# A change to a kernel

A Trainium2 kernel in raw Bass. Each change is traced through the code before it is run; then its result is given, and at the end why.

## The inputs

From the reference program:

~~~python
D_MODEL = 1024
BATCH = 1
SEQ = 256
DEPTH = 2
CTX_LEN = 256
GRID_W = 64
ROPE_BASE = 10000.0
NORM_EPS = 1e-6
LN_EPS = 1e-5
NEG_INF = -1e30
N_MOD = 9
FFN_RES = 0.5
D_FF = 2816
A_HEADS = 8
A_KV_HEADS = 2
A_HEAD_DIM = 64
A_WINDOW = 128
A_BLOCK = 128
B_CH = 512
B_KERNEL = 31
A_Q_W = A_HEADS * A_HEAD_DIM
A_KV_W = A_KV_HEADS * A_HEAD_DIM
AB_IN_W = A_Q_W + 2 * A_KV_W + 2 * B_CH
AB_OUT_W = A_Q_W + B_CH
C_HEADS = 8
C_Q_LORA = 256
C_KV_LORA = 256
C_NOPE = 128
C_ROPE = 64
C_V = 128
C_BLOCK = 128
kernel_name = "hybrid_prefix_dit_macaron_block"
_drawn_inputs = setup_inputs
def setup_inputs(seed: int = 0) -> dict:
    key = jax.random.key(seed)
    ks = jax.random.split(key, 32)
    f32 = jnp.float32
    n_even = (DEPTH + 1) // 2
    n_odd = DEPTH // 2
    def w(k, shape, fan_in, gain=1.0):
        return jax.random.normal(k, shape, f32) * (gain * fan_in ** -0.5)
    def ones_noise(k, shape):
        return 1.0 + 0.02 * jax.random.normal(k, shape, f32)
    def small(k, shape):
        return 0.02 * jax.random.normal(k, shape, f32)
    return {
        "x": jax.random.normal(ks[0], (BATCH, SEQ, D_MODEL), f32),
        "c": jax.random.normal(ks[1], (BATCH, D_MODEL), f32),
        "ctx": jax.random.normal(ks[2], (BATCH, CTX_LEN, D_MODEL), f32),
        "c_ctx": jax.random.normal(ks[3], (D_MODEL,), f32),
        "w_mod": w(ks[4], (DEPTH, D_MODEL, N_MOD * D_MODEL), D_MODEL, 0.5),
        "b_mod": small(ks[5], (DEPTH, N_MOD * D_MODEL)),
        "g_norm": ones_noise(ks[6], (DEPTH, 3, D_MODEL)),
        "ffn_w_in": w(ks[7], (DEPTH, 2, D_MODEL, 2 * D_FF), D_MODEL),
        "ffn_w_out": w(ks[8], (DEPTH, 2, D_FF, D_MODEL), D_FF),
        "ab_w_in": w(ks[9], (n_even, D_MODEL, AB_IN_W), D_MODEL),
        "a_sink": 0.5 * jax.random.normal(ks[10], (n_even, A_HEADS), f32),
        "b_w_dw": w(ks[11], (n_even, B_KERNEL, B_CH), B_KERNEL),
        "b_b_dw": small(ks[12], (n_even, B_CH)),
        "b_ln_g": ones_noise(ks[13], (n_even, B_CH)),
        "b_ln_b": small(ks[14], (n_even, B_CH)),
        "ab_w_out": w(ks[15], (n_even, AB_OUT_W, D_MODEL), AB_OUT_W),
        "c_w_dq": w(ks[16], (n_odd, D_MODEL, C_Q_LORA), D_MODEL),
        "c_g_q": ones_noise(ks[17], (n_odd, C_Q_LORA)),
        "c_w_uq": w(ks[18], (n_odd, C_Q_LORA, C_HEADS * (C_NOPE + C_ROPE)), C_Q_LORA),
        "c_w_dkv": w(ks[19], (n_odd, D_MODEL, C_KV_LORA + C_ROPE), D_MODEL),
        "c_g_kv": ones_noise(ks[20], (n_odd, C_KV_LORA)),
        "c_w_uk": w(ks[21], (n_odd, C_KV_LORA, C_HEADS * C_NOPE), C_KV_LORA),
        "c_w_uv": w(ks[22], (n_odd, C_KV_LORA, C_HEADS * C_V), C_KV_LORA),
        "c_w_o": w(ks[23], (n_odd, C_HEADS * C_V, D_MODEL), C_HEADS * C_V),
        "g_final": ones_noise(ks[24], (D_MODEL,)),
    }
def setup_inputs(seed=0):
    import zlib
    import numpy as np
    out = dict(_drawn_inputs(seed))
    spreads = {}
    factors = {'b_mod': 2.697,
     'g_norm': 8.0,
     'a_sink': 8.0,
     'b_b_dw': 28.725,
     'b_ln_g': 37.213,
     'b_ln_b': 41.964,
     'c_g_q': 8.0,
     'c_g_kv': 22.354,
     'g_final': 23.341}
    for name, (base, spread) in spreads.items():
        noise = np.random.default_rng([zlib.crc32(name.encode()), seed]).standard_normal(out[name].shape)
        drawn = base * np.exp(spread * noise) if base else spread * noise
        out[name] = __import__('jax').numpy.asarray(drawn.astype(out[name].dtype))
    for name, factor in factors.items():
        out[name] = (out[name] * factor).astype(out[name].dtype)
    return out
~~~

## The kernel

This version passes the check below. Parts that the changes do not touch are left out, as marked.

~~~python
from contextlib import ExitStack
import numpy as np
import concourse.bass as bass
from concourse import mybir
P = 128
D = 1024
DT = D // P
LAT, CTX = 256, 256
TOK = LAT + CTX
D_FF = 2816
GROUPS = (8, 8, 6)
SLAB = 2048
HALF = SLAB // 2
HEADS = 8
A_DIM, A_KV, B_CH, TAPS = 64, 2, 512, 31
CT = B_CH // P
PAD = TAPS // 2
NOPE, ROPE, C_V, LORA = 128, 64, 128, 256
N_MOD = 9
MODT = N_MOD * DT
GRID_W = 64
NORM_EPS, LN_EPS = 1e-6, 1e-5
NEG = -1e30
FFN_SLABS = sum(g + 4 for g in GROUPS)
W_FFN0 = 0
W_AB = W_FFN0 + FFN_SLABS
W_FFN1 = W_AB + 7 + 4
W_FFN2 = W_FFN1 + FFN_SLABS
W_MLA = W_FFN2 + FFN_SLABS
W_FFN3 = W_MLA + 6 + 4
N_SLABS = W_FFN3 + FFN_SLABS
FFN_W = (W_FFN0, W_FFN1, W_FFN2, W_FFN3)
FFN_STEPS = sum(GROUPS)
FFN_OUTS = 4 * len(GROUPS)
B_FFN = (0, FFN_OUTS + 4, 2 * FFN_OUTS + 4, 3 * FFN_OUTS + 8)
B_AB = FFN_OUTS
B_MLA = 3 * FFN_OUTS + 4
MOD_FIRST = 2 * DT
MOD_STEPS = FFN_SLABS - 4
MOD_PHASES = ((0, 1, 2, 3, 4), (0, 1, 2, 3, 4), (1,), ())
NORMS = ("ffn0", "ab", "ln", "ffn1", "ffn2", "mla", "cq", "ckv", "ffn3", "final")
NORM_TILES = {"ffn0": 2 * DT, "ab": 2 * DT, "ln": 4, "ffn1": 2 * DT, "ffn2": 2 * DT, "mla": 2 * DT, "cq": 2, "ckv": 2}
SPLIT = ("ab", "ffn1", "ffn2", "mla")
NORM_BASE, CALL = {}, {}
# ... lines 45 to 49 left out
RES = ("ffn0", "ab", "ffn1", "ffn2", "mla", "ffn3", "final")
SUM_BASE = {}
# ... lines 52 to 55 left out
SUB = {"ffn0": 0, "ab": 1, "ffn1": 2, "ffn2": 3, "mla": 4, "ffn3": 5}
V_G, V_BMOD, V_GF = 0, 48, 48 + 2 * MODT
V_BDW = V_GF + DT
V_LNG = V_BDW + CT
V_LNB = V_LNG + CT
V_GQ = V_LNB + CT
V_GKV = V_GQ + 2
V_SINK = V_GKV + 2
V_WDW = V_SINK + HEADS
N_VEC = V_WDW + CT * TAPS
C_ID, C_MASK, C_COS, C_SIN = 0, P, 3 * P, 3 * P + LAT
C_SEL = C_SIN + LAT
N_CONST = C_SEL + 2
COLT = 32
def build(nc, tokens, cond, cond_cols, vecs, consts, wmod, wstream, out):
    F32, F32R, I32 = mybir.dt.float32, mybir.dt.float32r, mybir.dt.int32
    ALU, ACT, AX = mybir.AluOpType, mybir.ActivationFunctionType, mybir.AxisListType
    ds = bass.ds
    with ExitStack() as ctx:
        def sb(name, shape, dt=F32, where=ctx):
            return where.enter_context(nc.sbuf_tensor(name, shape, dt))
        def sem(name):
            return ctx.enter_context(nc.semaphore(name))
# ... lines 79 to 83 left out
        raw = sb("raw", [P, 2, SLAB])
        w_hi = sb("w_hi", [P, 2, SLAB], F32R)
        w_lo = sb("w_lo", [P, 2, SLAB], F32R)
# ... lines 87 to 142 left out
        LOW, HIGH = slice(0, ROPE), slice(ROPE, 2 * ROPE)
        kr_even, kr_odd = q_lo[:, 6], q_hi[:, 6]
        AB_PT = [(x[:, 4:6], x[:, 6:8]) for x in (a_hi, a_lo)]
        MLA_PT = [(l_hi[:, 0:2], pt_hi1[:]), (l_lo[:, 0:2], pt_lo1[:])]
        ps = [ctx.enter_context(nc.psum_tensor(f"ps{i}", [P, 512], F32)) for i in range(8)]
        OUTB = 4
        S_BANK, PT_BANK, O_BANK, LN_BANK, NORM_BANK = (1, 4, 5), (6, 7), (0, 3), 2, 6
        HALF_BANK = (2, 4)
        MOD_BANK = (4, 5)
# ... lines 152 to 157 left out
        hi_ready = sem("hi_ready")
        lo_ready = sem("lo_ready")
# ... lines 160 to 217 left out
        kr_zeros = sem("kr_zeros")
        stored = sem("stored")
        OWN_TAPS = 12
        CONV_ADDS = 2 * TAPS - 1 - OWN_TAPS
        ADDS_AFTER = (0, 0, 4, 8, 12, 16, 20, 20)
        TAPS_AFTER = (0, 5, 19, 33, 41)
        CONV_OPS = 2 * (TAPS + 1) + OWN_TAPS
        TAPS_PIECE = (18, 5, 0, 0)
        assert TAPS_AFTER[4] + sum(TAPS_PIECE) == 2 * (TAPS + 1)
        CONV_BANK = (4, 5)
        def add_tap(n):
            return (1, n + 1) if n < TAPS - 1 else (3, n - (TAPS - 1) + OWN_TAPS)
        def tap_slot(n):
            return (ss[:, 0], ss[:, 1], tap_buf[:])[n % 3]
        def half(v):
            return slice(v * LAT, (v + 1) * LAT)
        def one_part(hi, lo, i):
            return [(slice(0, P), hi[:, i])], [(slice(0, P), hi[:, i], lo[:, i])]
        AB_PIECES = [(ps[0], *one_part(h_hi, h_lo, 4), ((0, LAT),), (step_done, 1))]
        for t in range(2):
            AB_PIECES.append((ps[2 + t], *one_part(h_hi, h_lo, t), ((0, LAT),), (slab_done, W_AB + 6)))
        AB_PIECES.append((ps[6], *one_part(h_hi, h_lo, 5), (), (step_done, 2)))
        for t in range(2):
            AB_PIECES.append((ps[7 * t], *one_part(h_hi, h_lo, 2 + t), ((0, LAT),), (slab_done, W_AB + 7)))
        AB_EARLY = 4
        MLA_STEPS = [[("kr", 0)], [("q", 0), ("q", 1)], [("q", 2), ("q", 3)], [("q", 4), ("q", 5)]]
# ... lines 244 to 246 left out
        for i in range(len(MLA_STEPS)):
            ends = {1: W_MLA + 3, 3: W_MLA + 4, 7: W_MLA + 5, 11: W_MLA + 6}.get(i)
            if ends is None:
                n_step += 1
# ... lines 251 to 253 left out
        MLA_PIECES, MLA_PIECES_BY = [], []
# ... lines 255 to 274 left out
        N_AB = len(AB_PIECES)
        ROPE_INDEX = {}
        CTX_INDEX = {}
# ... lines 278 to 282 left out
        def units(order):
            found, at = [], 0
            for h, qts in order:
                found.append((h, qts, at))
                at += len(qts)
            return found
        LATE = HEADS // 2
        AB_UNITS = units([(h, qts) for t in range(LATE) for qts in (((0, 0),), ((1, 0),), ((2, LAT), (3, LAT)))
                          for h in (t, t + LATE)])
        MLA_UNITS = units([(h, ((qt, 0),)) for h in range(HEADS) for qt in range(2)])
        AB_PAIRS = len(AB_UNITS) // 2
        LN_UNIT = 16
        def spans(qts):
            n = TOK // len(qts)
            return [(qt, key0, i * n, n) for i, (qt, key0) in enumerate(qts)]
        def pt_unit(buf, e, qts):
            pair = buf[e // 2 % 2].rearrange("p a n -> p (a n)")
            return pair.rearrange("p (k u n) -> p k u n", u=2, n=len(qts) * P)[:, :, e % 2]
        def pt_bank(e, qts):
            return ps[PT_BANK[e % 2]][:].rearrange("p (k n) -> p k n", n=len(qts) * P)
        def ab_out(buf, p):
            c, which = p // 3, p % 3
            n = P if which < 2 else 2 * P
            return [(slice(A_DIM * u, A_DIM * (u + 1)), slice(u * n, (u + 1) * n),
                     buf[A_DIM * u:A_DIM * (u + 1), c, which * P:which * P + n]) for u in range(2)]
        def mla_out(buf, p):
            return [(slice(0, P), slice(0, LAT), buf[:, p, 0:LAT])]
        block = ctx.enter_context(nc.Block())
        @block.sync
        def _(sp):
            def slab(w, slot, wait=None):
                if wait is not None:
                    sp.wait_ge(lo_ready, wait)
                sp.dma_start(raw[:, slot], wstream[ds(w, 1)].rearrange("a p n -> p (a n)")) \
                  .then_inc(raw_loaded[slot], 16)
            def mod_tile(n, slot, wait=None):
                if wait is not None:
                    sp.wait_ge(mod_dots, wait)
                sp.dma_start(mring[:, slot], wmod[ds(n, 1)].rearrange("a p n -> p (a n)")) \
                  .then_inc(mod_loaded[slot], 16)
            sp.dma_start(ccol[:], cond_cols).then_inc(in_cond, 16)
            for n in range(4):
                k = slice(2 * n, 2 * (n + 1))
                sp.dma_start(xT[:, k], tokens[:, k]).then_inc(in_tok[n], 16)
            sp.dma_start(cst[:], consts).then_inc(in_small, 16)
# ... lines 328 to 335 left out
            for j in range(4):
                mod_tile(MOD_FIRST + j, j, MOD_FIRST + j - 3)
            def plain(w0, w2):
                for w in range(w0, w2):
                    slab(w, w % 2, w - 1)
            def both(w0, n0, turns):
                with sp.Fori(0, turns) as i:
                    for j in range(2):
                        for k in range(2):
                            n = i * 4 + (n0 + 2 * j + k)
                            mod_tile(n, 2 * j + k, n - 3)
                        w = i * 2 + (w0 + j)
                        slab(w, (w0 + j) % 2, w - 1)
            both(4, MOD_FIRST + 4, MOD_STEPS // 2 - 1)
            plain(W_FFN0 + 2 + MOD_STEPS, W_FFN1 + 4)
            n0 = MOD_FIRST + 2 * MOD_STEPS
            for j in range(4):
                mod_tile(n0 + j, j, n0 + j - 3)
            both(W_FFN1 + 4, n0 + 4, MOD_STEPS // 2 - 1)
            plain(W_FFN1 + 2 + MOD_STEPS, W_FFN2 + 2 + GROUPS[0])
            n0 += 2 * MOD_STEPS
            for j in range(4):
                mod_tile(n0 + j, j, n0 + j - 3)
            plain(W_FFN2 + 2 + GROUPS[0], W_FFN2 + 4 + GROUPS[0])
            for j in range(2):
                for k in range(2):
                    n = n0 + 4 + 2 * j + k
                    mod_tile(n, 2 * j + k, n - 3)
                plain(W_FFN2 + 4 + GROUPS[0] + j, W_FFN2 + 5 + GROUPS[0] + j)
            w1 = W_FFN2 + 6 + GROUPS[0]
            assert n0 + 8 == 2 * MODT
            assert (w1 - N_SLABS) % 2 == 0
            with sp.Fori(w1, N_SLABS - 1, 2) as w:
                for j in range(2):
                    slab(w + j, (w1 + j) % 2, w + (j - 1))
            for k in range(DT):
                sp.wait_ge(y_ready, k + 1)
                sp.dma_start(out[:, k], spare[:, k * LAT:(k + 1) * LAT]).then_inc(stored, 16)
            sp.wait_ge(stored, 16 * DT)
        @block.gpsimd
        def _(pool):
            pool.memset(ones[:], 1.0).then_inc(gp_const, 1)
            pool.memset(cpad[:], 0.0).then_inc(gp_const, 1)
            pool.memset(ypad[:], 0.0).then_inc(gp_const, 1)
            def split_lo(w, slot):
                pool.wait_ge(hi_ready, w + 1)
                pool.tensor_tensor(w_lo[:, slot], raw[:, slot], w_hi[:, slot].bitcast(F32),
                                   ALU.subtract).then_inc(lo_ready, 1)
            def add_taps(first, last):
                for n in range(first, last):
                    c, tap = add_tap(n)
                    if n == 0:
                        pool.wait_ge(tap_first, 1)
                    if n == TAPS - 1:
                        pool.wait_ge(conv_op, CONV_OPS)
                    pool.wait_ge(tap_prod, n + 1)
                    if n >= 1:
                        pool.wait_ge(tap_add, n)
                    pool.tensor_tensor(conv[:, c], conv[:, c], tap_slot(n), ALU.add).then_inc(tap_add, 1)
            pool.wait_ge(lo_ready, W_AB + 2)
            for c in range(7):
                split_lo(W_AB + 2 + c, (W_AB + c) % 2)
                add_taps(ADDS_AFTER[c], ADDS_AFTER[c + 1])
            add_taps(ADDS_AFTER[7], CONV_ADDS)
            pool.wait_ge(lo_ready, W_MLA + 2)
            pool.memset(kr_even_hi[HIGH].bitcast(F32), 0.0).then_inc(kr_zeros, 1)
            pool.wait_ge(kr_zeros, 1)
            pool.memset(kr_odd_hi[LOW].bitcast(F32), 0.0).then_inc(kr_zeros, 1)
            pool.wait_ge(kr_zeros, 2)
            for w in range(W_MLA + 2, W_MLA + 8):
                split_lo(w, w % 2)
        @block.scalar
        def _(act):
            def split_hi(w, slot, base, i=None):
                value = 16 * (base // 2 + 1)
                act.wait_ge(raw_loaded[slot], value if i is None else i * 16 + value)
                act.activation(w_hi[:, slot], raw[:, slot], ACT.Copy).then_inc(hi_ready, 1)
            def square(name, n, src, dst):
                act.wait_ge(ss_sum, SUM_BASE[name] + n)
                act.activation(dst, src, ACT.Square).then_inc(sq_ready, 1)
            def norm_apply(name, tiles, emit):
                base = NORM_BASE[name]
                for k in range(tiles):
                    act.wait_ge(xn_ready, base + k + 1)
                    if k >= 2:
                        act.wait_ge(normed, base + k - 1)
                    emit(k)
            def modulated(name, v):
                s, base = SUB[name], NORM_BASE[name] + v * DT
                for k in range(DT):
                    act.wait_ge(xn_ready, base + k + 1)
                    act.activation(a_hi[:, k, half(v)], scaled[:, k], ACT.Identity,
                                   bias=shift[:, s, v, k:k + 1]).then_inc(nhi_ready, 1)
            def both_tail(name, w, b):
                for j in range(2):
                    act.wait_ge(slab_done, w + j + 1)
                    split_hi(w + j + 2, (w + j) % 2, w + j + 2)
                    for t in range(2):
                        act.wait_ge(out_free[t], b + j + 3)
                        square(name, 2 * j, xT[:, 2 * j + t], sq[:, t])
                for j in range(2, 4):
                    for t in range(2):
                        act.wait_ge(lat_added, 4 * SPLIT.index(name) + 2 * (j - 2) + t + 1)
                        square(name, 2 * j, xT[:, 2 * j + t, half(0)], sq[:, t, half(0)])
                act.wait_ge(slab_done, w + 3)
                split_hi(w + 4, w % 2, w + 4)
                for t in range(2):
                    act.wait_ge(out_free[t], b + 5)
                    square(name, 4, xT[:, 4 + t, half(1)], sq[:, t, half(1)])
                modulated(name, 0)
# ... lines 446 to 451 left out
            def lat_tail(name, w, b):
                for j in range(4):
                    if j < 3 and w + j + 2 < N_SLABS:
                        act.wait_ge(slab_done, w + j + 1)
                        split_hi(w + j + 2, (w + j) % 2, w + j + 2)
                    for t in range(2):
                        act.wait_ge(out_free[t], b + j + 3)
                        square(name, 2 * j, xT[:, 2 * j + t, half(0)], sq[:, t, half(0)])
                if w + 5 < N_SLABS:
                    act.wait_ge(slab_done, w + 4)
                    split_hi(w + 5, (w + 1) % 2, w + 5)
                    modulated(name, 0)
            def ffn(s, nt, tail):
                w, f, b = FFN_W[s], s * FFN_STEPS, B_FFN[s]
                for g, size in enumerate(GROUPS):
                    with act.Fori(0, size - 1, 2) as i:
                        for j in range(2):
                            act.wait_ge(slab_done, i + (w + j + 1))
                            act.wait_ge(raw_loaded[(w + j) % 2], i * 8 + 16 * ((w + j + 2) // 2 + 1))
                            act.activation(w_hi[:, (w + j) % 2], raw[:, (w + j) % 2],
                                           ACT.Copy).then_inc(hi_ready, 1)
                            act.activation(sil[:, (f + j) % 2, 0:nt], ps[2 * ((f + j) % 2)][:, 0:nt],
                                           ACT.Silu).then_inc(sil_ready, 1)
# ... lines 475 to 481 left out
                    with act.Fori(0, 3, 2) as i:
                        for j in range(2):
                            act.wait_ge(slab_done, i + (w + j + 1))
                            act.wait_ge(raw_loaded[(w + j) % 2], i * 8 + 16 * ((w + j + 2) // 2 + 1))
                            act.activation(w_hi[:, (w + j) % 2], raw[:, (w + j) % 2],
                                           ACT.Copy).then_inc(hi_ready, 1)
                    w, b = w + 4, b + 4
            def pieces(j, piece, base_wait=None):
# ... lines 490 to 555 left out
            def tap_products(first, last):
                for n in range(first, last):
                    c, tap = add_tap(n)
                    if n >= 3:
                        act.wait_ge(tap_add, n - 2)
                    act.activation(tap_slot(n).rearrange("p (v n) -> p v n", v=2), ypad[:, c, :, tap:tap + LAT],
                                   ACT.Copy, scale=vec[:, V_WDW + c * TAPS + tap:V_WDW + c * TAPS + tap + 1]) \
                       .then_inc(tap_prod, 1)
# ... lines 564 to 606 left out
            def ln_emit(k):
                for dst in (full[:, k % 2], a_hi[:, 4 + k]):
                    last = act.activation(dst, xn[:, k % 2], ACT.Silu, bias=vec[:, V_LNB + k:V_LNB + k + 1],
                                          scale=vec[:, V_LNG + k:V_LNG + k + 1])
                last.then_inc(nhi_ready, 1)
# ... lines 612 to 625 left out
            def lora_emit(g, nt, dst):
                def emit(k):
                    gcol = vec[:, g + k:g + k + 1]
                    act.activation(full[:, k % 2, 0:nt], xn[:, k % 2, 0:nt], ACT.Copy, scale=gcol)
                    act.activation(dst(k), xn[:, k % 2, 0:nt], ACT.Copy, scale=gcol).then_inc(nhi_ready, 1)
                return emit
            norm_apply("cq", 2, lora_emit(V_GQ, LAT, lambda k: l_hi[:, 0, k * LAT:(k + 1) * LAT]))
            def step_pieces(first, last):
                for i in range(first, last):
                    for j in range(MLA_PIECES_BY[i - 1] if i else N_AB, MLA_PIECES_BY[i]):
                        pieces(j, MLA_PIECES[j - N_AB])
                    if MLA_SIGNAL[i][0] is slab_done:
                        x = MLA_SIGNAL[i][1] - 1
                        split_hi(x + 2, x % 2, x + 2)
# ... lines 640 to 645 left out
            attention(MLA_UNITS, len(AB_UNITS), False, (NOPE + ROPE) ** -0.5, MLA_PT[0], mla_out)
            lat_tail("ffn3", W_MLA + 6, B_MLA)
            ffn(3, LAT, lambda w, b: lat_tail("final", w, b))
            base = NORM_BASE["final"]
# ... lines 650 to 654 left out
        def _(dve):
            count = [0]
            def link(ins):
                count[0] += 1
                ins.then_inc(chain, 1)
                dve.wait_ge(chain, count[0])
            def mod_dot(slot, value, n):
                dve.wait_ge(mod_loaded[slot], value)
                dve.wait_ge(mod_first, n + 1)
                dve.tensor_tensor_reduce(unread[:], mring[:, slot], cb[:, 0], 1.0, 0.0,
                                         ALU.mult, ALU.add, stage[:, 0, slot:slot + 1]).then_inc(mod_first, 1)
                dve.tensor_tensor_reduce(mring[:, slot], mring[:, slot], cb[:, 1], 1.0, 0.0, ALU.mult, ALU.add,
                                         stage[:, 1, slot:slot + 1]).then_inc(mod_dots, 1)
            def mod_store(n, done):
                dve.wait_ge(mod_dots, done)
                dve.tensor_copy(modc[:, :, ds(n, 4)], stage[:]).then_inc(mod_cols, 4)
                dve.wait_ge(mod_cols, done)
# ... lines 672 to 674 left out
                def summed(dst, c):
                    b = vec[:, V_BMOD + base + c * DT:V_BMOD + base + (c + 1) * DT]
                    return dve.tensor_tensor(dst, modc[:, :, base + c * DT:base + (c + 1) * DT],
                                             b.unsqueeze(1).to_broadcast([P, 2, DT]), ALU.add)
# ... lines 679 to 688 left out
            def add_square(name, n, sq_part, sum_part):
                dve.wait_ge(sq_ready, SUM_BASE[name] + n + 1)
                dve.wait_ge(ss_sum, SUM_BASE[name] + n)
                dve.tensor_tensor(sum_part, sum_part, sq_part, ALU.add).then_inc(ss_sum, 1)
            def first_squares(name, nt):
                dve.wait_ge(sq_ready, SUM_BASE[name] + 2)
                dve.tensor_tensor(ss[:, 0, 0:nt], sq[:, 0, 0:nt], sq[:, 1, 0:nt], ALU.add).then_inc(ss_sum, 2)
            def rsqrt(call, sums, c0, inv_n, eps):
                n = sums.shape[1]
                c = slice(c0, c0 + n)
                dve.wait_ge(colsum, call + 1)
                count[0] += 1
                dve.tensor_scalar(hv[:, c], sums, -0.5 * inv_n, -0.5 * eps, ALU.mult, ALU.add).then_inc(chain, 1)
                link(dve.tensor_scalar(rv[:, c], sums, inv_n, eps, ALU.mult, ALU.add))
                link(dve.tensor_scalar(ri[:, c], rv[:, c].bitcast(I32), -0.5, float(0x5F3759DF), ALU.mult, ALU.add))
                y = ri[:].bitcast(F32)
                for step in range(3):
                    for k in range(c0, c0 + n):
                        last = dve.scalar_tensor_tensor(out=rt[:, k:k + 1], in0=y[:, k:k + 1], scalar=hv[:, k:k + 1],
                                                        in1=y[:, k:k + 1], op0=ALU.mult, op1=ALU.mult)
                    link(last)
                    last = dve.scalar_tensor_tensor(out=ry[:, c], in0=rt[:, c], scalar=1.5, in1=y[:, c],
                                                    op0=ALU.add, op1=ALU.mult)
                    if step < 2:
                        link(last)
                    else:
                        last.then_inc(rstd_ready, 1)
                    y = ry[:]
            def norm_apply(name, bank, tiles, nt, src, dst_hi, dst_lo):
                base = NORM_BASE[name]
                dve.wait_ge(rstd_bc, CALL[name] + 1)
                for k in range(tiles + 1):
                    if k < tiles:
                        dve.tensor_tensor(xn[:, k % 2, 0:nt], src(k), ps[bank][:, 0:nt],
                                          ALU.mult).then_inc(xn_ready, 1)
                    if k >= 1:
                        e = k - 1
                        dve.wait_ge(nhi_ready, base + e + 1)
                        dve.tensor_tensor(dst_lo(e), full[:, e % 2, 0:nt], dst_hi(e).bitcast(F32),
                                          ALU.subtract).then_inc(normed, 1)
            def scale_tiles(name, v, call, rstd):
                s = SUB[name]
                dve.wait_ge(rstd_bc, call + 1)
                for k in range(DT):
                    if v:
                        dve.wait_ge(normed, NORM_BASE[name] + k + 1)
                    dve.scalar_tensor_tensor(out=scaled[:, k], in0=xT[:, k, half(v)], scalar=scale[:, s, v, k:k + 1],
                                             in1=rstd, op0=ALU.mult, op1=ALU.mult).then_inc(xn_ready, 1)
            def low_tiles(name, v):
                s, base = SUB[name], NORM_BASE[name] + v * DT
                for k in range(DT):
                    dve.wait_ge(nhi_ready, base + k + 1)
                    dve.scalar_tensor_tensor(out=a_lo[:, k, half(v)], in0=scaled[:, k], scalar=shift[:, s, v, k:k + 1],
                                             in1=a_hi[:, k, half(v)].bitcast(F32),
                                             op0=ALU.add, op1=ALU.subtract).then_inc(normed, 1)
            def residual(s, m, v, bank):
                c = half(v)
                return dve.scalar_tensor_tensor(out=xT[:, m, c], in0=bank[:, c], scalar=gate[:, s, v, m:m + 1],
                                                in1=xT[:, m, c], op0=ALU.mult, op1=ALU.add)
            def both_tail(s, name, w, b):
                def bank(j, t):
                    return ps[OUTB + 2 * (j % 2) + t]
                for j in range(2):
                    for t in range(2):
                        dve.wait_ge(*((slab_done, w + j + 1) if t else (tile0_done, b + j + 1)))
                        residual(s, 2 * j + t, 0, bank(j, t))
                        residual(s, 2 * j + t, 1, bank(j, t)).then_inc(out_free[t], 1)
                    split_lo(w + j + 2, (w + j) % 2)
                    if j == 0:
                        first_squares(name, TOK)
                    else:
                        for t in range(2):
                            add_square(name, 2 + t, sq[:, t], ss[:, 0])
                for j in range(2, 4):
                    for t in range(2):
                        dve.wait_ge(lat_done, 4 * SPLIT.index(name) + 2 * (j - 2) + t + 1)
                        residual(s, 2 * j + t, 0, bank(j, t)).then_inc(lat_added, 1)
                    for t in range(2):
                        add_square(name, 2 * j + t, sq[:, t, half(0)], ss[:, 0, half(0)])
                dve.wait_ge(tile0_done, b + 3)
                residual(s, 4, 1, bank(2, 0)).then_inc(out_free[0], 1)
                rsqrt(CALL[name], ps[HALF_BANK[0]][:, 0:2], 0, 1.0 / D, NORM_EPS)
                dve.wait_ge(slab_done, w + 3)
                residual(s, 5, 1, bank(2, 1)).then_inc(out_free[1], 1)
                scale_tiles(name, 0, CALL[name], ps[HALF_BANK[0]][:, 0:LAT])
                low_tiles(name, 0)
                for t in range(2):
                    dve.wait_ge(*((slab_done, w + 4) if t else (tile0_done, b + 4)))
                    residual(s, 6 + t, 1, bank(3, t)).then_inc(out_free[t], 1)
                for t in range(2):
                    add_square(name, 8 + t, sq[:, t, half(1)], ss[:, 0, half(1)])
                for t in range(2):
                    add_square(name, 10 + t, ss[:, 1, half(t)], ss[:, 0, half(1)])
                split_lo(w + 4, w % 2)
                split_lo(w + 5, (w + 1) % 2)
                rsqrt(CALL[name] + 1, ps[HALF_BANK[1]][:, 0:2], 2, 1.0 / D, NORM_EPS)
                scale_tiles(name, 1, CALL[name] + 1, ps[HALF_BANK[1]][:, 0:LAT])
                low_tiles(name, 1)
            def lat_tail(s, name, w, b):
                for j in range(4):
                    out_tiles(s, b, w, j, LAT)
                    if j == 0:
                        first_squares(name, LAT)
                    else:
                        for t in range(2):
                            add_square(name, 2 * j + t, sq[:, t, half(0)], ss[:, 0, half(0)])
                    if j < 3 and w + j + 2 < N_SLABS:
                        split_lo(w + j + 2, (w + j) % 2)
                rsqrt(CALL[name], ps[NORM_BANK][:, 0:2], 0, 1.0 / D, NORM_EPS)
                if w + 5 < N_SLABS:
                    scale_tiles(name, 0, CALL[name], ps[NORM_BANK][:, 0:LAT])
                    low_tiles(name, 0)
                    split_lo(w + 5, (w + 1) % 2)
            def out_tiles(s, b, w, j, nt, i=None):
                k = (lambda x: x) if i is None else (lambda x: i + x)
                for t in range(2):
                    dve.wait_ge(*((slab_done, k(w + j + 1)) if t else (tile0_done, k(b + j + 1))))
                    bank = ps[OUTB + 2 * ((b + j) % 2) + t]
                    m = 2 * j + t if i is None else i * 2 + (2 * j + t)
                    for v in range(nt // LAT):
                        c = slice(v * LAT, (v + 1) * LAT)
                        if i is None:
                            x, g = xT[:, m, c], gate[:, s, v, m:m + 1]
                        else:
                            x, g = xT[:, ds(m, 1), c].rearrange("p a n -> p (a n)"), gate[:, s, v, ds(m, 1)]
                        last = dve.scalar_tensor_tensor(out=x, in0=bank[:, c], scalar=g, in1=x,
                                                        op0=ALU.mult, op1=ALU.add)
                    last.then_inc(out_free[t], 1)
            def split_lo(w, slot, i=None):
                dve.wait_ge(hi_ready, w + 1 if i is None else i + (w + 1))
                dve.tensor_tensor(w_lo[:, slot], raw[:, slot], w_hi[:, slot].bitcast(F32),
                                  ALU.subtract).then_inc(lo_ready, 1)
            def ffn(s, nt, tail, n0=0, finals=()):
                mods = MOD_PHASES[s]
                if s == 0:
                    dve.wait_ge(cond_ready, 2)
                sub = (0, 2, 3, 5)[s]
                w, f, b = FFN_W[s], s * FFN_STEPS, B_FFN[s]
                dve.wait_ge(lo_ready, w + 2)
                phase = 0
                for g, size in enumerate(GROUPS):
                    with dve.Fori(0, size - 1, 2) as i:
                        for j in range(2):
                            slot = (f + j) % 2
                            if phase in mods:
                                mod_dot(2 * j, i * 8 + 16 * (n0 // 4 + 1), i * 2 + (n0 + 2 * j))
                            split_lo(w + j + 2, (w + j) % 2, i)
                            dve.wait_ge(sil_ready, i + (f + j + 1))
                            dve.tensor_tensor(prod[:, slot, 0:nt], sil[:, slot, 0:nt], ps[2 * slot + 1][:, 0:nt],
# ... lines 838 to 842 left out
                            lo = h_lo[:, ds(i + j, 1), 0:nt].rearrange("p a n -> p (a n)")
                            dve.tensor_tensor(lo, prod[:, slot, 0:nt], hi, ALU.subtract).then_inc(hid_ready, 1)
                        if phase in mods:
                            mod_store(i * 2 + n0, i * 2 + (n0 + 4))
# ... lines 847 to 856 left out
                    with dve.Fori(0, 3, 2) as i:
                        for j in range(2):
                            out_tiles(sub, b, w, j, nt, i)
                            split_lo(w + j + 2, (w + j) % 2, i)
                            if phase in mods:
                                mod_dot(2 * j, i * 8 + 16 * (n0 // 4 + 1), i * 2 + (n0 + 2 * j))
# ... lines 863 to 871 left out
            def rotate(src, dst):
                sw, t1, t2 = sq[:, 0, 0:LAT], sq[:, 0, LAT:TOK], sq[:, 1, 0:LAT]
                dve.stream_shuffle(sw, src, [(i + 16) % 32 for i in range(32)])
                link(dve.tensor_tensor(t1, src, cos, ALU.mult))
                link(dve.tensor_tensor(t2, sw, sin, ALU.mult))
                return dve.tensor_tensor(dst, t1, t2, ALU.add)
            def pieces(j, piece):
# ... lines 879 to 894 left out
                for rows, hi, lo in los:
                    last = dve.tensor_tensor(lo, whole[rows], hi.bitcast(F32), ALU.subtract)
                last.then_inc(piece_lo, 1)
            def tap_view(x):
                return x.rearrange("p (v n) -> p v n", v=2)
            def tap_operands(c, tap):
                return ypad[:, c, :, tap:tap + LAT], vec[:, V_WDW + c * TAPS + tap:V_WDW + c * TAPS + tap + 1]
# ... lines 902 to 923 left out
            def last_tile_taps(first, last):
                c, sums = 3, tap_view(ps[LN_BANK][:])
                for tap in range(first, last):
                    x, col = tap_operands(c, tap)
                    if tap == 0:
                        ins = dve.tensor_scalar(sums, x, col, vec[:, V_BDW + c:V_BDW + c + 1], ALU.mult, ALU.add)
                    else:
                        dve.wait_ge(conv_op, 2 * (TAPS + 1) + tap)
                        ins = dve.scalar_tensor_tensor(out=tap_view(conv[:, c]) if tap == OWN_TAPS - 1 else sums, in0=x,
                                                       scalar=col, in1=sums, op0=ALU.mult, op1=ALU.add)
                    ins.then_inc(conv_op, 1)
            def attention(units, u0, sink, factor, pt_hi_buf, pt_lo_buf, out_to, beside=None):
                for i in range(len(units) + 6):
                    if i < len(units):
                        h, qts, at = units[i]
                        b = slice(at, at + len(qts))
                        dve.wait_ge(scores_done, u0 + i + 1)
                        link(dve.tensor_reduce(smax[:, b], ps[S_BANK[i % 3]][:].rearrange("p (b n) -> p b n", b=len(qts)),
# ... lines 942 to 965 left out
                    if 3 <= i < len(units) + 3:
# ... lines 967 to 969 left out
                        dve.tensor_tensor(pt_unit(pt_lo_buf, e, qts), pt_bank(e, qts),
                                          pt_unit(pt_hi_buf, e, qts).bitcast(F32), ALU.subtract).then_inc(pt_lo, 1)
                    if i >= 7 and i % 2:
                        p = (i - 7) // 2
# ... lines 974 to 999 left out
            def first_low(k):
                for v in range(2):
                    n = 2 * k + v
                    dve.wait_ge(nhi_ready, n + 1)
                    dve.scalar_tensor_tensor(out=a_lo[:, k, half(v)], in0=scaled[:, n % 8],
                                             scalar=shift[:, 0, v, k:k + 1], in1=a_hi[:, k, half(v)].bitcast(F32),
                                             op0=ALU.add, op1=ALU.subtract).then_inc(normed, 1)
            rsqrt(CALL["ffn0"], ps[NORM_BANK][:, 0:4], 0, 1.0 / D, NORM_EPS)
            dve.wait_ge(in_small, 32)
# ... lines 1009 to 1063 left out
            norm_apply("ln", LN_BANK, CT, TOK, lambda k: conv[:, k], lambda k: a_hi[:, 4 + k], lambda k: a_lo[:, 4 + k])
            dve.wait_ge(lo_ready, W_AB + 9)
            both_tail(1, "ffn1", W_AB + 7, B_AB)
            n0 = ffn(1, TOK, lambda s, w, b: both_tail(s, "ffn2", w, b), n0, ((), (1, 0), (1, 1)))
# ... lines 1068 to 1086 left out
            attention(MLA_UNITS, len(AB_UNITS), False, (NOPE + ROPE) ** -0.5, *MLA_PT, mla_out)
            dve.wait_ge(lo_ready, W_MLA + 8)
            lat_tail(4, "ffn3", W_MLA + 6, B_MLA)
            ffn(3, LAT, lambda s, w, b: lat_tail(s, "final", w, b))
# ... lines 1091 to 1097 left out
        def _(pe):
            def passes(dst, lhs_hi, lhs_lo, rhs_hi, rhs_lo, start, stop):
                pe.matmul(dst, lhs_lo, rhs_hi, start=start, stop=False, skip_group_check=True)
                pe.matmul(dst, lhs_hi, rhs_lo, start=False, stop=False, skip_group_check=True)
                return pe.matmul(dst, lhs_hi, rhs_hi, start=False, stop=stop, skip_group_check=True)
            def weights(slot, c0, n=P):
                return w_hi[:, slot, c0:c0 + n], w_lo[:, slot, c0:c0 + n]
            def two_tiles(slot, banks, nt):
                for k in range(DT):
                    for t in range(2):
                        last = passes(ps[banks[t]][:, 0:nt], *weights(slot, t * HALF + k * P),
                                      a_hi[:, k, 0:nt], a_lo[:, k, 0:nt], k == 0, k == DT - 1)
                return last
# ... lines 1111 to 1124 left out
            def head(name, w):
                pe.wait_ge(hi_ready, w + 1)
                sweep(name, w, (0, 1), 0, 0)
                sweep(name, w, (0, 1), 0, 1)
                pe.wait_ge(hi_ready, w + 2)
                sweep(name, w + 1, (2, 3), 0, 0)
                if name in SPLIT:
                    half_colsum(name, 1)
                sweep(name, w + 1, (2, 3), 0, 1)
                pe.wait_ge(lo_ready, w + 1)
                last = sweep(name, w, (0, 1), 0, 2)
                if name in ("mla", "ffn3"):
                    last.then_inc(slab_done, 1)
                if name in SPLIT:
                    token_spread(CALL[name] + 1, HALF_BANK[1], 2, 2)
                pe.wait_ge(lo_ready, w + 2)
                last = sweep(name, w + 1, (2, 3), 0, 2)
                if name == "ffn3":
# ... lines 1143 to 1153 left out
            def token_colsum(bank, sums, nt):
                for c in range(nt // P):
                    last = pe.matmul(ps[bank][:, c:c + 1], sums[:, c * P:(c + 1) * P], ones[:, 0:1],
                                     start=True, stop=True)
                last.then_inc(colsum, 1)
            def half_colsum(name, v):
                pe.wait_ge(ss_sum, SUM_BASE[name] + 8 + 4 * v)
                token_colsum(HALF_BANK[v], ss[:, 0, half(v)], LAT)
            def token_spread(call, bank, c0, n):
                pe.wait_ge(rstd_ready, call + 1)
                for c in range(n):
                    last = pe.matmul(ps[bank][:, c * P:(c + 1) * P], ry[:, c0 + c:c0 + c + 1].to_broadcast([P, P]), ident,
                                     start=True, stop=True)
                last.then_inc(rstd_bc, 1)
            def lat_norm(name):
                pe.wait_ge(ss_sum, SUM_BASE[name] + 8)
                token_colsum(NORM_BANK, ss[:, 0], LAT)
                token_spread(CALL[name], NORM_BANK, 0, 2)
            def out_slab(b, slot, j, kt, hi, lo, nt, w, i=None, waits=None):
                k0 = (lambda x: x) if i is None else (lambda x: i + x)
                pe.wait_ge(lo_ready, k0(w + j + 1))
                for t in range(2):
                    pe.wait_ge(out_free[t], k0(b + j + 1))
                def product(t, k):
                    return passes(ps[OUTB + 2 * ((b + j) % 2) + t][:, 0:nt], *weights(slot, (t * kt + k) * P),
                                  hi[:, k, 0:nt], lo[:, k, 0:nt], k == 0, k == kt - 1)
# ... lines 1180 to 1192 left out
            def both_tail(name, b, w, kt, hi, lo, inputs):
                for j in range(2):
                    out_slab(b, (w + j) % 2, j, kt, hi, lo, TOK, w, None, inputs if j == 0 else None)
                def product(v, j, t):
                    c = half(v)
                    if v:
                        pe.wait_ge(lat_added, 4 * SPLIT.index(name) + 2 * (j - 2) + t + 1)
                    for k in range(kt):
                        last = passes(ps[OUTB + 2 * (j % 2) + t][:, c], *weights((w + j) % 2, (t * kt + k) * P),
                                      hi[:, k, c], lo[:, k, c], k == 0, k == kt - 1)
                    return last
                for j in range(2, 4):
                    pe.wait_ge(lo_ready, w + j + 1)
                    for t in range(2):
                        pe.wait_ge(out_free[t], b + j + 1)
# ... lines 1208 to 1214 left out
            def ffn(s, name, nt, tail):
                w, f, b = FFN_W[s], s * FFN_STEPS, B_FFN[s]
                for g, size in enumerate(GROUPS):
# ... lines 1218 to 1220 left out
                    with pe.Fori(0 if g else 2, size - 1, 2) as i:
                        for j in range(2):
                            p, slot = (f + j) % 2, (w + j) % 2
                            pe.wait_ge(hi_ready, i + (w + j + 1))
                            pe.wait_ge(pair_free, i + (f + j + 1))
                            for t in range(2):
                                bank = ps[2 * p + t][:, 0:nt]
                                for k in range(DT):
# ... lines 1229 to 1231 left out
                                    pe.matmul(bank, hi, a_lo[:, k, 0:nt], start=False, stop=False,
                                              skip_group_check=True)
                            pe.wait_ge(lo_ready, i + (w + j + 1))
                            for t in range(2):
                                bank = ps[2 * p + t][:, 0:nt]
# ... lines 1237 to 1242 left out
                    def hidden(k, f=f, size=size):
                        if k >= size - 4:
                            pe.wait_ge(hid_ready, f - size + k + 1)
# ... lines 1246 to 1252 left out
            def ffn_tail(name):
                return lambda w, b, size, inputs: both_tail(name, b, w, size, h_hi, h_lo, inputs)
# ... lines 1255 to 1302 left out
            def mod_chunk(m):
                if m >= 2:
                    pe.wait_ge(mod_cols, 2 * m - 2)
                for h in range(2):
                    n = 2 * m + h
                    pe.wait_ge(mod_loaded[n % 4], 16 * (n // 4 + 1))
                    for j in range(4):
                        last = pe.matmul(ps[MOD_BANK[m % 2]][COLT * j:COLT * (j + 1), 0:2 * P], cpad[:, 4 * h + j],
                                         mring[:, n % 4, j * 2 * P:(j + 1) * 2 * P], start=h == 0, stop=h == 1,
                                         skip_group_check=True)
                    last.then_inc(mod_dots, 1)
            def turn_chunk(m):
                pe.wait_ge(mod_rows, m + 1)
                for s in range(2):
                    c = (m % 2) * LAT + s * P
                    last = pe.matmul(ps[MOD_BANK[m % 2]][:, LAT + 2 * s:LAT + 2 * s + 2], mod_rows_sb[:, c:c + P],
                                     cst[:, C_SEL:C_SEL + 2], start=True, stop=True)
                last.then_inc(mod_turned, 1)
            def first_products(w, k):
                if k == 0:
                    pe.wait_ge(hi_ready, w + 1)
                pe.wait_ge(nhi_ready, 2 * k + 2)
                for part in range(3):
                    if part == 1:
                        pe.wait_ge(normed, 2 * k + 2)
                    if part == 2 and k == 0:
                        pe.wait_ge(lo_ready, w + 1)
                    lhs, rhs = (w_lo if part == 2 else w_hi), (a_lo if part == 1 else a_hi)
                    for t in range(2):
# ... lines 1332 to 1359 left out
            for c in range(2, CT):
                pe.wait_ge(lo_ready, w + c + 1)
                pe.wait_ge(glu_done, c - 1)
                two_tiles((w + c) % 2, (2 * (c % 2), 2 * (c % 2) + 1), TOK).then_inc(slab_done, 1)
            pe.wait_ge(lo_ready, w + 5)
            pe.wait_ge(glu_done, 3)
            for t in range(2):
# ... lines 1367 to 1369 left out
                last.then_inc(slab_done if t else step_done, 1)
            pe.wait_ge(lo_ready, w + 6)
            pe.wait_ge(glu_done, 4)
            two_tiles((w + 5) % 2, (2, 3), TOK).then_inc(slab_done, 1)
# ... lines 1374 to 1376 left out
            last.then_inc(step_done, 1)
            pe.wait_ge(lo_ready, w + 7)
            pe.wait_ge(piece_lo, 1)
            two_tiles((w + 6) % 2, (0, 7), TOK).then_inc(slab_done, 1)
            pe.wait_ge(piece_lo, 3)
            def ab_chunks(h, qt, k0):
                r = slice(A_DIM * (h // 4), A_DIM * (h // 4 + 1))
                hi, lo = [x[r, h % 4, qt * P:(qt + 1) * P] for x in (h_hi, h_lo)]
                k_hi, k_lo = h_hi[r, 4, k0:TOK], h_lo[r, 4, k0:TOK]
                return [(lo, k_hi), (hi, k_lo), (hi, k_hi)]
            def ab_v(h, kt):
                return h_hi[:, 5, kt * P:(kt + 1) * P], h_lo[:, 5, kt * P:(kt + 1) * P]
            def ab_beside(i):
                if i == 2:
                    pe.wait_ge(piece_lo, AB_EARLY)
                if i == 3:
                    pe.wait_ge(piece_lo, N_AB)
                if i == LN_UNIT + 1:
                    pe.wait_ge(ln_sum, 1)
                    pe.matmul(ps[LN_BANK][:], ones[:], ss[:, 0], start=True, stop=True).then_inc(ln_mean, 1)
                if i == LN_UNIT + 6:
                    pe.wait_ge(stat_add, 2)
                    token_colsum(LN_BANK, ss[:, 0], TOK)
            attention(AB_UNITS, 0, ab_chunks, True, ab_v, AB_PT, ab_beside)
            token_spread(CALL["ln"], LN_BANK, 0, 4)
            def ab_inputs(k):
                if k < 4:
                    pe.wait_ge(ot_lo, 3 * (k + 1))
                else:
                    pe.wait_ge(normed, NORM_BASE["ln"] + k - 3)
# ... lines 1407 to 1412 left out
            token_colsum(NORM_BANK, ss[:, 0], LAT)
            pe.wait_ge(lo_ready, w + 3)
            pe.wait_ge(lat_copy, 2)
            slot = (w + 2) % 2
# ... lines 1417 to 1424 left out
            def queries(i, slot, c0):
                for t in range(4):
                    for k in range(2):
                        c = k * LAT
                        last = passes(ps[2 * (i % 3) + t // 2][:, (t % 2) * LAT:(t % 2 + 1) * LAT],
                                      *weights(slot, c0 + (2 * t + k) * P), l_hi[:, 0, c:c + LAT],
                                      l_lo[:, 0, c:c + LAT], k == 0, k == 1)
                return last
            def step(i, emit):
                if i >= 3:
                    pe.wait_ge(piece_lo, MLA_PIECES_BY[i - 3])
                emit().then_inc(MLA_SIGNAL[i][0], 1)
            step(1, lambda: queries(1, slot, HALF))
            token_spread(CALL["ckv"], NORM_BANK + 1, 0, 4)
            pe.wait_ge(lo_ready, w + 4)
            step(2, lambda: queries(2, (w + 3) % 2, 0))
            step(3, lambda: queries(3, (w + 3) % 2, HALF))
            pe.wait_ge(normed, NORM_BASE["ckv"] + 2)
            pe.wait_ge(lo_ready, w + 5)
            def nope_keys(i):
                def emit():
                    for t in range(2):
                        m = 2 * (i - 4) + t
                        for k in range(2):
                            last = passes(ps[2 * (i % 3) + t][:], *weights((w + 4) % 2, (2 * m + k) * P),
                                          l_hi[:, 1 + k], l_lo[:, 1 + k], k == 0, k == 1)
                    return last
                return emit
            def values(i):
                def emit():
                    kt = i - 8
                    for t in range(2):
                        for k in range(2):
                            last = passes(ps[2 * (i % 3) + t][:], l_hi[:, 1 + k, kt * P:(kt + 1) * P],
                                          l_lo[:, 1 + k, kt * P:(kt + 1) * P],
                                          *weights((w + 5) % 2, k * D + t * 512, 512), k == 0, k == 1)
                    return last
                return emit
            for i in range(4, 8):
                step(i, nope_keys(i))
            pe.wait_ge(lo_ready, w + 6)
            for i in range(8, 12):
                step(i, values(i))
            pe.wait_ge(piece_lo, N_AB + len(MLA_PIECES))
            pe.wait_ge(kr_zeros, 2)
            def mla_chunks(h, qt, k0):
                n, c = h // 2, (h % 2) * LAT + qt * P
                hi, lo = q_hi[:, n, c:c + P], q_lo[:, n, c:c + P]
                tile = h // 2
                rn, rc = 4 + tile // 2, (tile % 2) * LAT + qt * P
                both, k_both, k_hi = (q_lo, kr_odd, kr_odd_hi) if h % 2 else (q_hi, kr_even, kr_even_hi)
                both = both[:, rn, rc:rc + P]
                return [(lo, a_hi[:, h]), (hi, a_lo[:, h]), (hi, a_hi[:, h]), (both, k_both), (both, k_hi[:])]
            def mla_v(h, kt):
                n, c = 2 * kt + h // 4, (h % 4) * C_V
                return h_hi[:, n, c:c + C_V], h_lo[:, n, c:c + C_V]
# ... lines 1481 to 1485 left out
            def last_tail(w, b, size, inputs):
                for j in range(4):
                    out_slab(b, (w + j) % 2, j, size, h_hi, h_lo, LAT, w, None, inputs if j == 0 else None)
            ffn(3, "ffn3", LAT, last_tail)
            lat_norm("final")
def _tiles(w, rows, width):
    k, m = w.shape
    return w.reshape(rows, P, m // width, width).transpose(2, 1, 0, 3)
# ... lines 1494 to 1497 left out
    slabs, at = [], 0
# ... lines 1499 to 1506 left out
def _pairs(w, rows):
    t = _tiles(w, rows, P)
    return t.reshape(t.shape[0] // 2, 2, P, rows * P).transpose(0, 2, 1, 3).reshape(-1, P, 2 * rows * P)
# ... lines 1510 to 1531 left out
def _columns(a):
    return a.reshape(-1, P).T
def _constants():
# ... lines 1535 to 1543 left out
    sign = np.tile(np.concatenate([-np.ones(half // 2), np.ones(half // 2)]), 2)
    cos, sin = np.cos(ang).T, (np.sin(ang) * sign).T
    sel = np.tile(np.eye(COLT)[:, 0:2], (P // COLT, 1))
    c = np.concatenate([np.eye(P), mask0, mask1, np.tile(cos, (2, 1)), np.tile(sin, (2, 1)), sel], axis=1)
    return np.ascontiguousarray(c, dtype=np.float32)
def kernel(x, c, ctx, c_ctx, w_mod, b_mod, g_norm, ffn_w_in, ffn_w_out, ab_w_in, a_sink, b_w_dw, b_b_dw,
# ... lines 1550 to 1576 left out
    args = [nc.dram_tensor(k, a.shape, mybir.dt.from_np(a.dtype), kind="ExternalInput").ap()
            for k, a in arrays.items()]
    out = nc.dram_tensor("out", [P, DT, LAT], mybir.dt.float32, kind="ExternalOutput").ap()
# ... lines 1580 to 1583 left out
~~~

## The check

Each version is built for the chip and then run in the instruction-level simulator with its race detector on. The run must end, and the outputs must be finite and agree with the reference within bounds. A version can fail by a data race, a semaphore race, a deadlock, NaN or inf, wrong values, a read of memory that it has not written, or a refusal by the build. The simulator fills memory that was never written with NaN and refuses most reads of bytes that still belong to an earlier tile.

## Change 1, to the kernel above

~~~diff
--- before.py
+++ after.py
@@ -392,12 +392,22 @@
                     if n >= 1:
                         pool.wait_ge(tap_add, n)
                     pool.tensor_tensor(conv[:, c], conv[:, c], tap_slot(n), ALU.add).then_inc(tap_add, 1)
-            pool.wait_ge(lo_ready, W_AB + 2)
+            def stage_low(w0):
+                pool.wait_ge(lo_ready, w0)
+                for w in (w0, w0 + 1):
+                    pool.wait_ge(hi_ready, w + 1)
+                    for n in range(4):
+                        c = slice(n * 512, (n + 1) * 512)
+                        last = pool.tensor_tensor(w_lo[:, w % 2, c], raw[:, w % 2, c], w_hi[:, w % 2, c].bitcast(F32),
+                                                  ALU.subtract)
+                    last.then_inc(lo_ready, 1)
+            stage_low(W_AB)
             for c in range(7):
                 split_lo(W_AB + 2 + c, (W_AB + c) % 2)
                 add_taps(ADDS_AFTER[c], ADDS_AFTER[c + 1])
             add_taps(ADDS_AFTER[7], CONV_ADDS)
-            pool.wait_ge(lo_ready, W_MLA + 2)
+            for w0 in (W_FFN1, W_FFN2, W_MLA):
+                stage_low(w0)
             pool.memset(kr_even_hi[HIGH].bitcast(F32), 0.0).then_inc(kr_zeros, 1)
             pool.wait_ge(kr_zeros, 1)
             pool.memset(kr_odd_hi[LOW].bitcast(F32), 0.0).then_inc(kr_zeros, 1)
@@ -779,8 +789,6 @@
                     add_square(name, 8 + t, sq[:, t, half(1)], ss[:, 0, half(1)])
                 for t in range(2):
                     add_square(name, 10 + t, ss[:, 1, half(t)], ss[:, 0, half(1)])
-                split_lo(w + 4, w % 2)
-                split_lo(w + 5, (w + 1) % 2)
                 rsqrt(CALL[name] + 1, ps[HALF_BANK[1]][:, 0:2], 2, 1.0 / D, NORM_EPS)
                 scale_tiles(name, 1, CALL[name] + 1, ps[HALF_BANK[1]][:, 0:LAT])
                 low_tiles(name, 1)
~~~

### Trace

1. The diff, hunk by hunk.
- Hunk 1a (GpSimd): `pool.wait_ge(lo_ready, W_AB + 2)` is replaced by `stage_low(W_AB)`. It waits `lo_ready >= w0`. For w = w0, w0+1 it then waits `hi_ready >= w+1`, issues four 512-column subtractions reading `raw` and `w_hi` and writing `w_lo[:, w % 2, c]`, and increments `lo_ready` on the fourth.
- Hunk 1b (GpSimd): `pool.wait_ge(lo_ready, W_MLA + 2)` is replaced by `stage_low` for W_FFN1, W_FFN2 and W_MLA. The two `kr_*_hi` memsets with `kr_zeros` follow directly.
- Hunk 2 (VectorE `both_tail`): `split_lo(w + 4, ...)` and `split_lo(w + 5, ...)` are removed, and with them two `hi_ready` waits and two `lo_ready` increments.

2. Numbers. FFN_SLABS = 12+12+10 = 34, so W_AB = 34, W_FFN1 = 45, W_FFN2 = 79, W_MLA = 113, W_FFN3 = 123. The four tails have w+4 = 34, 45 (`both_tail(1, "ffn1", W_AB + 7, ...)`, 41+4), 79 and 113, which match the four `stage_low` calls. Slots: `w % 2` in `stage_low` equals the old `w % 2` for slab w+4 and `(w + 1) % 2` for slab w+5. The same eight slabs get one increment each, so the totals are unchanged. `lat_tail` keeps its own `split_lo`.

3. Operand legality. All operands are SBUF fp32 or F32R with 128 partitions, and 4 × 512 = 2048 = SLAB, with the last piece 1536:2048. GpSimd touches no PSUM. Each piece has the same partition range for input and output. No new allocation is made.

4. Can two engines both supply one value of `lo_ready`? Tail with w = 30: VectorE splits slabs 32 and 33 in the `j in range(2)` loop, giving 33 and 34. GpSimd waits 34, then produces 35 and 36, then 37 to 43 for slabs 36 to 42.
- VectorE resumes behind `dve.wait_ge(lo_ready, W_AB + 9)` = 43 and produces 44 and 45 for slabs 43 and 44. GpSimd waits 45 and produces 46 and 47.
- VectorE's next split sits behind `dve.wait_ge(lo_ready, w + 2)` = 47 in `ffn`. The same line gives 81 for s = 2.
- For 113: GpSimd produces 114 to 121, and VectorE waits `W_MLA + 8` = 121.

Each handover is fenced by a wait, so the count has one producer at a time.

5. Is `w_lo[:, slot]` overwritten while TensorE still reads slab w−2? GpSimd waits `hi_ready >= 35` for slab 34. ScalarE increments that in `split_hi(w + 4, ...)` after `act.wait_ge(slab_done, w + 3)` = 33, which is the end of slab 32 in slot 0. The `split_hi` for w+5 lies in lines left out of ScalarE's `both_tail` and is not guessed at. The removed VectorE split relied on the same `hi_ready` wait alone. The earlier `w_lo` write of slab 32 is covered by `lo_ready >= 34`.

6. Does the increment on the fourth piece cover pieces 0 to 2? The SP loads slab 36 into `raw[:, 0]` after `lo_ready >= 35`, and TensorE reads `w_lo` after `pe.wait_ge(lo_ready, w + 1)`. The Trainium skill, "GPSIMD Engine Reference", states that each Q7 core starts the next instruction only after finishing its own share, and that completion needs all eight cores done with writes landed. Each core therefore finishes its partitions of pieces 0 to 2 before its share of piece 3. The four pieces use disjoint columns and read nothing another piece wrote. How the detector treats the three pieces without an increment is not shown, which leaves a small risk.

7. Deadlock? `add_taps(ADDS_AFTER[7], CONV_ADDS)` precedes `stage_low(45)` on GpSimd. The adds are needed by the "ln" norm, which precedes `both_tail(1, "ffn1")`, so they finish before 45 is reached. Slabs 34 and 35 need only `hi_ready` and `lo_ready >= 34`, neither of which depends on later GpSimd work. Removing two VectorE waits cannot block. No cycle appears.

8. What VectorE loses. After the removed splits come `rsqrt(CALL + 1)`, behind `colsum`, then `scale_tiles` behind `rstd_bc` and `normed`, then `low_tiles` behind `nhi_ready`. The writes to `hv`, `rv`, `ri`, `rt` and `ry` go to columns 2:4, disjoint from the first call's 0:2. The `colsum` wait follows `pe.wait_ge(ss_sum, SUM_BASE + 12)`, so the preceding `add_square` instructions are complete. The lost `hi_ready >= w+6` implied `slab_done >= w+3` or more. The write `a_lo[:, k, half(1)]` still follows `colsum` call+2, an increment TensorE issues in `head` after all tail products. The Trainium skill, "TensorE: Matmul & The Clock Gate", says matmuls complete in program order, so that closes it.

9. Who else leaned on `lo_ready` as a statement about VectorE's progress? Before, `lo_ready = w0+2` meant that VectorE had finished all twelve squares and the last `residual` of the tail. Now it means only that ScalarE reached `split_hi` of w0+1.
- TensorE `head`: part 2 of the sweeps writes banks 0 to 3. Bank 2 (HALF_BANK[0]) is read by `scale_tiles(name, 0)`, but `sweep(name, w + 1, (2, 3), 0, 0)` already writes it before any `lo_ready` wait, so the guard is in `sweep`, which is left out.
- `half_colsum(name, 1)` writes bank 4 after `ss_sum`. That is unchanged.
- GpSimd `add_taps`: it waits `tap_first`, `tap_prod`, `conv_op` and `tap_add` itself. The `ss` slots are written by ScalarE later, unchanged.

10. The memsets are the exposed case. `kr_even_hi[HIGH]` and `kr_odd_hi[LOW]` were zeroed after `lo_ready >= 115` from VectorE. Now they follow GpSimd's own `stage_low(113)` with no wait between.
- The definitions of `kr_even_hi` and `kr_odd_hi` lie in the left-out lines 87 to 142. The wait at 115 also served the following `split_lo` handover, so its position does not prove that these buffers alias anything.
- What is still known at the memset: `lo_ready >= 113` (VectorE past j = 1 of the tail) and `hi_ready >= 115` (ScalarE past `modulated(name, 0)`, hence `xn_ready` of half 0, and `slab_done >= 112` at least).
- If the buffers shared bytes with `sq`, `ss` or `scaled`, a race with the half-1 work would open. The printed lines show no such sharing.
- The memset touches bytes other than the `w_lo` pieces before it. The reader waits `pe.wait_ge(kr_zeros, 2)`.

11. GpSimd neighbours after staging. `split_lo(36, 0)` rewrites `w_lo[:, 0]`, written by the slab 34 pieces. It waits `hi_ready >= 37`, which needs the load of slab 36 after `lo_ready >= 35`. The write after write is ordered through the SP and ScalarE. The same chain holds for slab 115 through `lo_ready >= 114`.

12. Weighing. Counts, slots and handovers close, and the arithmetic is the same subtraction. The riskiest new access is the four-piece write of `w_lo` read by TensorE, closed by `last.then_inc(lo_ready, 1)` with `pe.wait_ge(lo_ready, w + 1)`. Next are the `kr_*_hi` memsets with weaker ordering, whose storage is not printed. Should the version fail, a data race at one of these two is the likely form. On the printed lines the forecast is a pass.

Verdict before the run: it passes the check (chance of passing: 66 in 100).

### Result

The version failed with a data race.

~~~text
RaceCondition: Serialization hazard (Pool instruction with Q7 core 4 writing SBUF partitions 64-79 then Pool instruction with Q7 core 0 writing SBUF partitions 64-79): the earlier instruction is Pool instruction #96 and engine Pool is only synchronized with Pool instructions through #88 when the current instruction issues; two Q7 cores both reading, or both writing, the same 16 SBUF partitions at the same time can corrupt data and hang the Pool engine (seen on trn2 hardware). Make the Pool engine wait for the earlier instruction's completion before it issues the current one.
Earlier instruction:
I-576 :  PL TensorTensor out=[dt.float32r@w_lo_set+1536:[[4096, 128], [1, 512]]] in=[dt.float32@raw_set+1536:[[4096, 128], [1, 512]], dt.float32@w_hi_set+1536:[[4096, 128], [1, 512]]] op=AluOpType.subtract  update:S[lo_ready]++1
Current instruction:
I-577 :  PL Memset out=[dt.float32@kr_even_hi_set+32768:[[512, 64], [1, 512]]] mode=Const constant=0  update:S[kr_zeros]++1
~~~

## Trying a fix

Pool #96 is the fourth piece of slab 114 in `stage_low(W_MLA)`: slot 0, column 1536, all 128 partitions, so core 4 writes 64-79. The current instruction is `pool.memset(kr_even_hi[HIGH]...)`, whose operand starts at partition 64, so core 0 writes 64-79. `stage_low(W_MLA)` issues eight pieces, #89 to #96; its opening `lo_ready` wait for 113 covers only through #88, and its `hi_ready` waits do not cover the pieces. The change replaced `pool.wait_ge(lo_ready, W_MLA + 2)`, which stood before the memset, by staging that ends without a wait. A repair can wait for 115, the count after #96, before the memset. Inside `stage_low` it would also hold three stages whose next printed Pool operands span all partitions. The second memset and following splits already wait on `kr_zeros`.

~~~diff
--- before.py
+++ after.py
@@ -409,4 +409,5 @@
             for w0 in (W_FFN1, W_FFN2, W_MLA):
                 stage_low(w0)
+            pool.wait_ge(lo_ready, W_MLA + 2)
             pool.memset(kr_even_hi[HIGH].bitcast(F32), 0.0).then_inc(kr_zeros, 1)
             pool.wait_ge(kr_zeros, 1)
~~~

Only GpSimd's own two stage increments take `lo_ready` from 113 to 115, so the wait ends after #96 and cannot block on work behind it. VectorE resumes its splits only at 121, so no foreign increment can fill the count. No count or space changes. The remaining risk is that 115 no longer proves VectorE's last squares and residuals done, which matters only if the unprinted `kr` storage shares bytes with them. That seems unlikely, so a pass is expected. Chance of passing: 85 in 100.

The patched version passed the check.

The run confirms that a wait for 115 before the first memset clears the report, and the check found no second fault; it was not run on a chip. That VectorE adds nothing to `lo_ready` between 115 and 121 rests in part on the left-out lines 1068 to 1086. The patch cures the fault: the memset issues only after the earlier piece has completed. It gives up only the overlap of the last pieces with the memset, and all the staging stays on GpSimd. The printed lines show no other place to mend.

## Why change 1 failed

The message supplies the rule: two Q7 cores must not both write, or both read, the same 16 partitions at once, whatever the bytes. Before the change, VectorE supplied the awaited value long after GpSimd's earlier work had completed. The Trainium skill, "GPSIMD Engine Reference", agrees that consecutive Pool instructions are no barrier between cores. Whether the two cores meet on a chip depends on timing.

The trace in hindsight. Step 10 reached the place ("Now they follow GpSimd's own `stage_low(113)` with no wait between") and closed it wrongly: "The memset touches bytes other than the `w_lo` pieces before it." It took disjoint bytes to make GpSimd neighbours safe, and it did not compare partition ranges: 0-127 against `HIGH`, 64-127.

The printed code showed the pattern. `pool.wait_ge(kr_zeros, 1)` separates the `HIGH` memset from the `LOW` one, and `pool.wait_ge(kr_zeros, 2)` separates the `LOW` memset from the 128-partition `split_lo`. Each of these changes of partition range carried a completion wait, even between different buffers, and the change removed the wait at the range change before them.

Step 12 ranked the four-piece write first and the memsets second, the latter for their storage. The patched version keeps that write. It also keeps the memsets unordered against VectorE's half-1 work, so the aliasing suspicion of step 10 raised no report. The counts 34, 45, 79, 113 and 115 are right.

Step 5 also errs where it says that the removed VectorE split "relied on the same `hi_ready` wait alone". Before both removed splits, VectorE's `both_tail` had passed `dve.wait_ge` on `slab_done` for `w + 4`, so they also followed TensorE's work on slab w+3. GpSimd does not make that wait, so for slab w+5 it depends on ScalarE's order in the left-out lines. The check reported no fault there.

To carry over. When a change puts new GpSimd instructions next to existing ones or removes a GpSimd wait, compare the partition ranges of the neighbours, not only their bytes. Where the ranges overlap but start at different partitions, so that two cores would both read, or both write, the same 16 partitions, check that a wait on the earlier instruction's completion stands between them.
